# A change to a kernel

A Trainium2 kernel in raw Bass. Each change is traced through the code before it is run; then its result is given, and at the end why.

## The inputs

From the reference program:

~~~python
D_MODEL = 1024
BATCH = 1
SEQ = 1024
DEPTH = 1
MIX_WIDTH = D_MODEL
ATTN_WIDTH = MIX_WIDTH // 2
RET_WIDTH = MIX_WIDTH - ATTN_WIDTH
HEAD_DIM = 64
N_Q_HEADS = ATTN_WIDTH // HEAD_DIM
N_KV_HEADS = 2
GQA_GROUP = N_Q_HEADS // N_KV_HEADS
WINDOW = 128
BLOCK = 128
RET_HEADS = 4
RET_DK = RET_WIDTH // RET_HEADS
RET_DV = RET_WIDTH // RET_HEADS
CHUNK = 128
D_FF = 4 * D_MODEL
EPS = 1e-6
NEG_INF = -1e30
IN_SPLITS = (ATTN_WIDTH, N_KV_HEADS * HEAD_DIM, N_KV_HEADS * HEAD_DIM, RET_HEADS * RET_DK, RET_HEADS * RET_DK, RET_HEADS * RET_DV, RET_WIDTH)
IN_WIDTH = ATTN_WIDTH + 2 * N_KV_HEADS * HEAD_DIM + 2 * RET_HEADS * RET_DK + RET_HEADS * RET_DV + RET_WIDTH
kernel_name = 'hybrid_swa_sink_retention_adaln_block'
_drawn_inputs = setup_inputs
def setup_inputs(seed: int = 0) -> dict:
    key = jax.random.key(seed)
    ks = jax.random.split(key, 14)
    f32 = jnp.float32
    def normal(k, shape, scale):
        return jax.random.normal(k, shape, f32) * scale
    return {
        'x': normal(ks[0], (BATCH, SEQ, D_MODEL), 1.0),
        'c': normal(ks[1], (BATCH, D_MODEL), 1.0),
        'norm1_g': 1.0 + normal(ks[2], (DEPTH, D_MODEL), 0.05),
        'norm2_g': 1.0 + normal(ks[3], (DEPTH, D_MODEL), 0.05),
        'w_ada': normal(ks[4], (DEPTH, D_MODEL, 6 * D_MODEL), 0.5 * D_MODEL ** -0.5),
        'b_ada': normal(ks[5], (DEPTH, 6 * D_MODEL), 0.02),
        'w_in': normal(ks[6], (DEPTH, D_MODEL, IN_WIDTH), D_MODEL ** -0.5),
        'q_norm_g': 1.0 + normal(ks[7], (DEPTH, HEAD_DIM), 0.05),
        'k_norm_g': 1.0 + normal(ks[8], (DEPTH, HEAD_DIM), 0.05),
        'sinks': normal(ks[9], (DEPTH, N_Q_HEADS), 0.5),
        'ret_norm_g': 1.0 + normal(ks[10], (DEPTH, RET_WIDTH), 0.05),
        'w_out': normal(ks[11], (DEPTH, MIX_WIDTH, D_MODEL), MIX_WIDTH ** -0.5),
        'w_mlp1': normal(ks[12], (DEPTH, D_MODEL, D_FF), D_MODEL ** -0.5),
        'w_mlp2': normal(ks[13], (DEPTH, D_FF, D_MODEL), D_FF ** -0.5),
    }
def setup_inputs(seed=0):
    import zlib
    import numpy as np
    out = dict(_drawn_inputs(seed))
    spreads = {}
    factors = {'norm1_g': 3.787,
     'q_norm_g': 8.0,
     'k_norm_g': 8.0,
     'sinks': 200.0,
     'ret_norm_g': 7.364,
     'norm2_g': 8.0}
    for name, (base, spread) in spreads.items():
        noise = np.random.default_rng([zlib.crc32(name.encode()), seed]).standard_normal(out[name].shape)
        drawn = base * np.exp(spread * noise) if base else spread * noise
        out[name] = __import__('jax').numpy.asarray(drawn.astype(out[name].dtype))
    for name, factor in factors.items():
        out[name] = (out[name] * factor).astype(out[name].dtype)
    return out
~~~

## The kernel

This version passes the check below. Parts that the changes do not touch are left out, as marked.

~~~python
from contextlib import ExitStack
import concourse.bass as bass
from concourse import mybir
F32 = mybir.dt.float32
F32R = mybir.dt.float32r
ALU = mybir.AluOpType
ACT = mybir.ActivationFunctionType
AX_X = mybir.AxisListType.X
P = 128
D = 1024
S = 1024
KT = D // P
NB = S // P
HALF = 512
# ... lines 15 to 23 left out
N_OUT = D // P
XS = 4
HK = KT // 2
PAIRS = 16
CHUNK_PAIRS = 4
CHUNKS = PAIRS // CHUNK_PAIRS
# ... lines 30 to 34 left out
B11, B21, T2, T1, T3, B22, NT4 = range(7)
A11, A12, S2, S1, S3, S4, A22 = range(7)
# ... lines 37 to 56 left out
UP_SUMS = [("e25", 0), ("c22", 0), ("c11", 1), ("c11", 0), ("c12", 0), ("e25", 1), ("c22", 1), ("c21", 0), ("c12", 1),
           ("c21", 1), ("c11", 2)]
SQUARES = [("b22", 0), ("b11", 0), ("b12", 0), ("b21", 0), ("b22", 1), ("b11", 1), ("b12", 1)]
for _p in range(2, PAIRS):
    _more = _p + 1 < PAIRS
    UP_COPIES += [("e1", _p + 1)] * _more + [("e5", _p), ("e2", _p)]
    UP_SUMS += [("c11", _p + 1)] * _more + [("e25", _p), ("c22", _p), ("c12", _p), ("c21", _p)]
    SQUARES += [("b21", _p - 1)] + [("b11", 2)] * (_p == 2) + [("b11", _p + 1)] * _more + [("b22", _p), ("b12", _p)]
SQUARES += [("b21", PAIRS - 1)]
def count(table, name, p):
# ... lines 67 to 73 stand in the diff
C_W = 1552
V_C, V_BADA, V_N1, V_N2, V_RET, V_QG, V_KG, V_ROWS = 0, 8, 56, 64, 72, 76, 77, 78
def shape_constants():
    import numpy as np
    c = np.zeros((P, C_W), np.float64)
# ... lines 79 to 92 left out
def hybrid_layer(nc, x, c, norm1_g, norm2_g, w_ada, b_ada, w_in, q_norm_g, k_norm_g, sinks,
                 ret_norm_g, w_out, w_mlp1, w_mlp2, consts, x_spill, out):
    ctx = ExitStack()
    with ctx:
        KB = 1024
        BASE = 16512
        ACTS, REG, WTS, TMPB, TMP = BASE, BASE + 64 * KB, BASE + 160 * KB, BASE + 184 * KB, BASE + 200 * KB
        def at(name, shape, off, dt=F32):
            return nc.alloc_sbuf_tensor_at(name, [P] + shape, dt, offset=off)
        act_hi = at("act_hi", [KT, S], ACTS, F32R)
        act_lo = at("act_lo", [KT, S], ACTS + 32 * KB, F32R)
        proj = at("proj", [N_PROJ, S], REG + 8 * KB)
        x1t = at("x1t", [KT, S], REG)
        CMB = {B11: (ACTS, ACTS + 8 * KB), B22: (ACTS + 16 * KB, ACTS + 24 * KB), B21: (ACTS + 32 * KB, ACTS + 40 * KB),
               T3: (ACTS + 48 * KB, ACTS + 56 * KB), T1: (REG + 32 * KB, REG + 40 * KB), T2: (REG + 48 * KB, REG + 64 * KB),
               NT4: (REG + 56 * KB, REG + 72 * KB)}
        cmb_hi = [at(f"cmb_hi{i}", [HK, HALF], CMB[i][0], F32R) for i in range(7)]
        cmb_lo = [at(f"cmb_lo{i}", [HK, HALF], CMB[i][1], F32R) for i in range(7)]
        cmb_f = [at(f"cmb_f{i}", [HK, HALF], CMB[i][1]) for i in range(7)]
        wm_hi = at("wm_hi", [7 * HK, P], REG + 80 * KB, F32R)
        wm_lo = at("wm_lo", [7 * HK, P], WTS + 8 * KB, F32R)
        wm_f = at("wm_f", [7 * HK, P], WTS + 8 * KB)
        RAW = [[[WTS + (4 * o + 2 * l) * KB for l in range(2)] for o in range(2)],
# ... lines 116 to 121 stand in the diff
        w_lo = at("w_lo", [2, KT, P], WTS + 16 * KB, F32R)
        cst = at("cst", [C_W], TMP)
        small = {}
        o = TMP + C_W * 4
        for name, *shape in (("vec", V_ROWS), ("ct", KT), ("ada", 6 * KT), ("a1", KT), ("a2", KT), ("qg8", 1), ("eps", 1),
# ... lines 127 to 191 left out
        def sem(name):
            return ctx.enter_context(nc.semaphore(name))
# ... lines 194 to 205 left out
        s_evp, s_eva, s_evb, s_rel = (sem(n) for n in ("proj_stored", "out_a_added", "out_b_added", "relu_done"))
# ... lines 207 to 232 left out
        s_h2, s_f2, s_act2 = sem("normed2"), sem("normed2_shifted"), sem("normed2_split")
        s_tf, s_th, s_tl = sem("normed2_sums"), sem("normed2_sums_hi"), sem("normed2_sums_split")
        s_rawm = [sem("mlp_raw_loaded_0"), sem("mlp_raw_loaded_1")]
        s_s, s_whm, s_wlm = sem("weight_sums"), sem("mlp_weights_hi"), sem("mlp_weights_split")
# ... lines 237 to 242 stand in the diff
        out_t = out[0].rearrange("(b p) n -> p b n", p=P)
        block = ctx.enter_context(nc.Block())
        def wait(eng, s, v):
            if not isinstance(v, int) or v > 0:
                eng.wait_ge(s, v)
        def wait_used(eng, t):
            if t >= T_A:
                eng.wait_ge(s_mma, 3 if t == T_A else 2 * min(t - T_A + 1, N_OUT))
            elif t >= 0:
                eng.wait_ge(s_mmp, t + 1)
        def n_loads(t):
            return 2 if TQ <= t < TQ + GQA or T_A <= t < T_B else 1
        def loaded(t):
# ... lines 256 to 262 stand in the diff
            return 4 * (w - 1) + 2 * (i == A12)
        def blocks_of(i):
            return slice(HK * i, HK * (i + 1))
        def hi_of(w, i):
# ... lines 267 to 269 left out
        def slot_free(eng, w, i):
            if is_early(w, i):
                eng.wait_ge(s_mmb, N_OUT + early_tile(w, i) + 2)
            elif w:
# ... lines 274 to 290 left out
        def n_c11(p):
            return count(UP_SUMS, "c11", p)
# ... lines 293 to 298 left out
        def n_c21(p):
            return count(UP_SUMS, "c21", p)
        def n_b11(p):
            return count(SQUARES, "b11", p)
        def n_b22(p):
            return count(SQUARES, "b22", p)
        def n_b12(p):
            return count(SQUARES, "b12", p)
# ... lines 307 to 314 stand in the diff
                ("Z", False, 0, 1), ("X", False, 1, 0))
        ACC1 = 0
        NU = NB * NKV
        T_ATT = TQ + GQA
# ... lines 319 to 321 left out
        OUT_A = [(0, 0), (1, 0), (0, 1), (1, 1)] + [(m, half) for m in range(2, N_OUT) for half in range(2)]
        NORM2_UNITS = {N_OUT + 1: 1, N_OUT + 2: 1, N_OUT + 3: 1, N_OUT + 4: 1, N_OUT + 5: 1, N_OUT + 6: 1, N_OUT + 7: 2}
        assert sum(NORM2_UNITS.values()) == KT
        EARLY_HI = {4: [(0, A11), (0, A12)], 5: [(0, S1)], 6: [(0, S2)], 7: [(0, S4)], 8: [(0, S3), (0, A22)],
# ... lines 326 to 330 left out
        def _(sp):
            sp.dma_start(vrow[V_C:V_C + KT, :], c.rearrange("b (t p) -> (b t) p", p=P)).then_inc(s_c, 16)
            sp.dma_start(cst[:, 0:C_BLK], consts[:, 0:C_BLK]).then_inc(s_id, 16)
            for n in range(NB):
                if n >= XS:
                    sp.wait_ge(s_xtp, n - XS + 1)
                    sp.wait_ge(s_ssq, n - XS + 1)
                sp.dma_start(xin[:, n % XS, :], x[0, n * P:(n + 1) * P, :]).then_inc(s_xin[n], 16)
# ... lines 339 to 344 left out
            def load(slot, src, ks=KT):
                sp.dma_start(w_raw[:, slot, 0:ks, :], src).then_inc(s_raw[slot], 16)
            w_ada_k = w_ada[0].rearrange("(b p) n -> p b n", p=P)
            def load_rows(k):
                for j in range(2):
                    sp.dma_start(ada_rows[k][:, :, j, :], w_ada_k[:, :, j * D + k * P:j * D + (k + 1) * P]).then_inc(s_rows[k], 16)
# ... lines 351 to 363 left out
            for t in range(T_M):
                wait(sp, s_wlo, t - 1)
# ... lines 366 to 380 left out
                if t == 1:
                    for k in range(1, KT - 1):
                        load_rows(k)
                    sp.wait_ge(s_xtp, NB)
                    sp.wait_ge(s_ssq, NB)
                    load_rows(KT - 1)
                    sp.dma_start(cst[:, C_BLK:], consts[:, C_BLK:]).then_inc(s_cst, 16)
                if t == T_B + 2:
                    sp.wait_ge(s_mma, 2 * N_OUT)
                    sp.wait_ge(s_rt, NB)
                    sp.wait_ge(s_inn, NB)
                    sp.wait_ge(s_qd, NB - 1)
                    load_pair(0)
            sp.wait_ge(s_wlo, T_M)
            load_pair(1)
            def store(p, sem_done, dst, src):
                q, j = divmod(p, CHUNK_PAIRS)
                sp.dma_start(h_spill[q, dst, :, j, :].rearrange("i p n -> p i n"), stage[:, src, :]).then_inc(sem_done, 16)
            def store_b11(p):
                sp.wait_ge(s_sq, n_b11(p))
                store(p, s_stb11, slice(0, 1), slice(p % 2, p % 2 + 1))
            def store_b22(p):
                sp.wait_ge(s_sq, n_b22(p))
# ... lines 404 to 421 stand in the diff
                sp.wait_ge(s_wlm, SPLIT[p, A22])
                if p == 1:
                    sp.wait_ge(s_s, 4 * p + 4)
                load_pair(p + 2)
                if p == PAIRS - 1:
                    load_in_place(0, T3)
                    load_in_place(0, T2)
# ... lines 429 to 439 stand in the diff
                if p == 2:
                    store_b11(2)
                if p + 1 < PAIRS:
                    store_b11(p + 1)
                    if p == PAIRS - 2:
                        hidden_stored(0)
                        load_in_place(0, B11)
                        load_in_place(0, B21)
                    store_b22(p)
            for i in (B22, NT4):
                load_in_place(0, i)
            for w in range(PAIRS, 2 * PAIRS):
                q, pp = divmod(w - PAIRS, CHUNK_PAIRS)
                if w + 2 < 2 * PAIRS:
                    sp.wait_ge(s_wlm, SPLIT[w, A22])
                    load_pair(w + 2)
                if w == PAIRS + 1:
# ... lines 457 to 464 stand in the diff
                    load_combination(q + 1, B21, early[1])
                if pp == CHUNK_PAIRS - 1 and q + 1 < CHUNKS:
                    for i in (T2, T1, T3, B22, NT4):
                        load_in_place(q + 1, i)
            for i in range(4):
                sp.wait_ge(s_ost, KT - 1 + i)
                m, half = ((6, 0), (7, 1), (6, 1), (7, 0))[i]
                blocks = slice(half * NB // 2, (half + 1) * NB // 2)
                sp.dma_start(out_t[:, blocks, tokens(m)], ost[m][:, blocks, :]).then_inc(s_last, 16)
            sp.wait_ge(s_last, 64)
        @block.gpsimd
        def _(pool):
# ... lines 477 to 498 left out
            for u in range(4 * KT):
                load_ada2(u)
                if 2 <= u < KT + 2:
                    pool.dma_start(x_spill[u - 2], xt[:, u - 2, :]).then_inc(s_spill, 16)
            def back(m):
                pool.dma_start(x1t[:, m, :], x_spill[m]).then_inc(s_back[m], 16)
# ... lines 505 to 512 left out
            def q_decayed(n):
                wait(pool, s_o, n)
# ... lines 515 to 524 left out
            def weight_sum(w, i):
# ... lines 526 to 532 left out
                elif i == S2:
                    pool.wait_ge(s_s, 4 * w + sum_order(w).index(S1) + 1)
                    pool.tensor_tensor(out, s1, a11[:, :, :], ALU.subtract).then_inc(s_s, 1)
                elif i == S4:
                    pool.wait_ge(s_s, 4 * w + sum_order(w).index(S2) + 1)
                    pool.tensor_tensor(out, a12[:, :, :], s2, ALU.subtract).then_inc(s_s, 1)
                else:
                    pool.tensor_tensor(out, a11[:, :, :], a21[:, :, :], ALU.subtract).then_inc(s_s, 1)
# ... lines 541 to 562 left out
        def _(pe):
# ... lines 564 to 581 left out
            for n in range(NB):
                pe.wait_ge(s_xin[n], 16)
                wait(pe, s_xt, n - 1)
# ... lines 585 to 794 left out
            def x1_sums(half):
# ... lines 796 to 798 left out
                wait(pe, s_sd2, half)
# ... lines 800 to 803 left out
            def x1_spread(half):
                pe.wait_ge(s_diag2, half + 1)
                wait(pe, s_h2, half * KT)
                pe.matmul(ps[:, 6, :], ones[:, :], flat(diag2[:, :, :]), start=True, stop=True).then_inc(s_rinv2, 1)
            for b in range(2 * N_OUT):
# ... lines 809 to 811 left out
                if b < 2:
                    pe.wait_ge(s_eva, 2 * N_OUT - 1 + b)
                elif b < 4:
                    pe.wait_ge(s_kdn if b == 2 else s_rvn, NB)
                wait(pe, s_evb, b - 3)
# ... lines 817 to 848 left out
            def first_products(p):
                if p == 0:
                    pe.wait_ge(s_evb, 2 * N_OUT - 2)
# ... lines 852 to 858 left out
                if p == 0:
                    pe.wait_ge(s_evb, 2 * N_OUT)
                if p == AHEAD:
                    pe.wait_ge(s_cd, n_c12(0))
                elif p > AHEAD:
                    pe.wait_ge(s_cd, n_c11(p - 2))
                product(p, A12, up_bank(p, "W"), True, None if p else normed(2))
            def v_free(p):
                if p == 0:
                    pe.wait_ge(s_sd2, 2)
                elif p == 1:
                    pe.wait_ge(s_cd, n_c11(0))
                elif p == 2:
                    pe.wait_ge(s_cd, n_c21(0))
# ... lines 873 to 877 left out
            def y_free(p):
                if p == 0:
                    pe.wait_ge(s_h2, 2 * KT)
                elif p == 1:
                    pe.wait_ge(s_cd, n_c11(1))
                elif p == 2:
                    pe.wait_ge(s_cd, n_c12(1))
                else:
                    pe.wait_ge(s_cd, n_c21(p - 2))
            for p in range(AHEAD):
                first_products(p)
            for p in range(PAIRS):
                if AHEAD <= p + 1 < PAIRS:
                    first_products(p + 1)
                for i in up_order(p):
# ... lines 893 to 898 left out
                    elif i == S2:
                        pe.wait_ge(s_ec, n_e1(p))
                        product(p, S2, up_bank(p, "X"), False, None if p else normed_sums(4))
                    elif i == S4:
                        pe.wait_ge(s_ec, n_e5(p))
                        product(p, S4, up_bank(p, "V"), False, None if p else normed_sums(6))
                    else:
                        pe.wait_ge(s_cd, n_c22(p))
                        product(p, A22, up_bank(p, "Y"), False, None if p else normed_sums(8))
            def turn(m, half, bank):
                for n in range(NB // 2):
                    tr = pe.transpose(ps[:, bank, tokens(n)], x1t[:, m, tokens(half * NB // 2 + n)], ident)
# ... lines 911 to 917 stand in the diff
                d = w - PAIRS
                q, pp = divmod(d, CHUNK_PAIRS)
                e = 7 * d
                def added(n):
# ... lines 922 to 927 left out
                for i, (bank, first, _, _) in enumerate(DOWN):
                    if i in (S2, S3, S4, A22):
                        added(e + {S2: 1, S3: 3, S4: 4, A22: 5}[i])
                    if q == CHUNKS - 1 and pp:
                        if i in (S2, S4):
                            m = 2 * (pp - 1) + (i == S4)
                            added(e - (i == S2))
                            wait(pe, s_ost, m)
# ... lines 936 to 947 left out
        def _(act):
            def split_hi(t, slot, count):
                ks = k_tiles(t)
                act.wait_ge(s_raw[slot], count)
                if t >= T_B:
                    act.activation(wo_hi[:, t - T_B, :, :], w_raw[:, slot, 0:ks, :], ACT.Copy).then_inc(s_whi, 1)
                    return
                if t == 2:
                    act.wait_ge(s_adap, KT - 1)
                    act.activation(we_hi[:, 0, :, :], w_raw[:, 0, :, :], ACT.Copy).then_inc(s_whi, 1)
                    return
                wait_used(act, t - (4 if t == 4 else 2))
                act.activation(w_hi[:, slot, 0:ks, :], w_raw[:, slot, 0:ks, :], ACT.Copy).then_inc(s_whi, 1)
# ... lines 961 to 969 left out
            def rms_copy(half):
                act.wait_ge(s_rbp, half + 1)
                act.activation(rbc[:, HALVES[half]], ps[:, 6 + half, :], ACT.Copy).then_inc(s_rbc, 1)
            def ada_copy(k):
                act.wait_ge(s_adap, k + 1)
                wait(act, s_col, k - 1)
                act.activation(asb[:, k % 2, :], ps[:, 4 + k % 2, 0:2 * P], ACT.Copy).then_inc(s_asb, 1)
# ... lines 977 to 981 left out
            for n in range(NB):
                act.wait_ge(s_xin[n], 16)
                wait(act, s_ssq, n - 1)
# ... lines 985 to 991 left out
            act.activation(vec[:, :], ps[:, 5, 0:V_ROWS], ACT.Copy).then_inc(s_vec, 1)
# ... lines 993 to 1033 left out
            def probs_copy(n):
                b0 = 0 if n else 1
                act.wait_ge(s_pt, n + 1)
                wait(act, s_pv, n)
                act.activation(prt[:, b0:, :, :].rearrange("p b g n -> p (b g n)"),
                               ps[:, 4 + 2 * b0:8, :].rearrange("p b n -> p (b n)"), ACT.Copy).then_inc(s_pe, 1)
# ... lines 1040 to 1047 left out
            for t in range(N_PROJ):
# ... lines 1049 to 1072 left out
                act.activation(proj[:, t, :], bank_pair(t % 2), ACT.Silu if RG <= t < RV else ACT.Copy).then_inc(s_evp, 1)
                if t < T_ATT and t != TV:
                    squares(t)
            def ret_v(n):
                act.wait_ge(s_rt, n + 1)
                wait(act, s_o, n)
                wait(act, s_kv, n)
                act.activation(flat(rvn[:, :, :]), ps[:, 3, :], ACT.Copy).then_inc(s_rvn, 1)
            def ret_hi(n):
                act.wait_ge(s_rvl, n + 1)
                act.activation(act_hi[:, HK:, tokens(n)], rvl[:, :, :], ACT.Copy).then_inc(s_rhi, 1)
            def ret_norm(n):
# ... lines 1085 to 1087 left out
                wait(act, s_ot, n)
# ... lines 1089 to 1114 left out
            def weight_hi(w, i):
                out = hi_of(w, i)
                if i in (A11, A12, A22):
# ... lines 1118 to 1120 left out
                    act.activation(out, raw_of(w)[o][l][:, :, :], ACT.Copy).then_inc(s_whm, 1)
                else:
                    act.wait_ge(s_s, 4 * w + sum_order(w).index(i) + 1)
                    act.activation(out, wm_f[:, blocks_of(i), :], ACT.Copy).then_inc(s_whm, 1)
# ... lines 1125 to 1128 left out
            def norm2_first():
                k = unit[0]
                act.wait_ge(s_h2, unit[0] + 1)
                shifted(cmb_f[T2 if k < HK else NT4][:, k % HK, :])
                shifted(cmb_hi[B11 if k < HK else B21][:, k % HK, :]).then_inc(s_f2, 1)
                unit[0] += 1
            def norm2_second():
                k = unit[0] - KT
                act.wait_ge(s_h2, unit[0] + 1)
                if k < HK:
                    shifted(cmb_f[T3][:, k, :]).then_inc(s_f2, 1)
                else:
                    shifted(cmb_f[B22][:, k - HK, :])
                    shifted(cmb_hi[B22][:, k - HK, :]).then_inc(s_f2, 1)
                unit[0] += 1
            def sums_hi(n, i, part):
                act.wait_ge(s_tf, n)
                if i in (T2, NT4):
                    act.wait_ge(s_pd, PRODUCT[1 if i == T2 else 2, A12])
                h = halves_of(part)
                act.activation(cmb_hi[i][:, h, :], cmb_f[i][:, h, :], ACT.Copy).then_inc(s_th, 1)
            for b in range(2 * N_OUT):
# ... lines 1151 to 1157 left out
                act.wait_ge(s_evb, b + 1)
# ... lines 1159 to 1162 left out
                act.activation(sq2[:, b % 2, :], x1t[:, m, HALVES[half]], ACT.Square).then_inc(s_sq2, 1)
# ... lines 1164 to 1171 left out
            def e1(p):
                act.wait_ge(s_pd, PRODUCT[p, A11])
                if p == 0:
                    act.wait_ge(s_ss2, 2)
                if p >= 2:
                    act.wait_ge(s_tt, 4 * (p - 2) + 1)
                    act.wait_ge(s_stb11, 16 * p)
                act.activation(stage[:, p % 2, :], up_bank(p, "X"), ACT.Copy).then_inc(s_ec, 1)
            def e5(p):
                act.wait_ge(s_pd, PRODUCT[p, S1])
                if p:
                    act.wait_ge(s_tt, 4 * (p - 1) + 3)
                    act.wait_ge(s_stb22, 16 * p)
                act.activation(stage[:, ST_B22, :], up_bank(p, "V"), ACT.Copy).then_inc(s_ec, 1)
            def e2(p):
                act.wait_ge(s_cd, n_e25(p))
                if p:
# ... lines 1189 to 1194 stand in the diff
                act.wait_ge(s_pd, PRODUCT[PAIRS - 1 + CHUNK_PAIRS * q, i])
                for part in range(2):
                    act.activation(cmb_hi[i][:, halves_of(part), :], src[:, halves_of(part), :], ACT.Copy).then_inc(s_ch, 1)
            for _ in range(3):
                norm2_second()
            sums_hi(1, T1, 0)
# ... lines 1201 to 1203 left out
            sums_hi(2, T1, 1)
# ... lines 1205 to 1210 left out
            sums_hi(4, T2, 0)
            sums_hi(6, T2, 1)
            e5(0)
            sums_hi(7, NT4, 0)
            sums_hi(8, NT4, 1)
            e2(0)
            for p in range(PAIRS):
                if p >= 2:
                    weight_hi(p, A22)
                    if p == 2:
# ... lines 1221 to 1228 stand in the diff
                weight_hi(p + 1, S3)
                weight_hi(p + 1, S1)
                if p == 0:
# ... lines 1232 to 1243 stand in the diff
                    combination_hi(0, B21)
            def stage_out(m):
                act.wait_ge(s_ftr, 2 * m + 2)
                if m == 4:
                    act.wait_ge(s_wlm, SPLIT[2 * PAIRS - 1, A22])
                act.activation(ost[m][:, :, :].rearrange("p (h b) n -> p h (b n)", h=2),
                               ps[:, TURN_BANK:TURN_BANK + 2, :], ACT.Copy).then_inc(s_ost, 1)
            for w in range(PAIRS, 2 * PAIRS):
                q, pp = divmod(w - PAIRS, CHUNK_PAIRS)
                more, ends = w + 1 < 2 * PAIRS, pp == CHUNK_PAIRS - 1 and q + 1 < CHUNKS
                weight_hi(w, A22)
# ... lines 1255 to 1258 left out
                if pp == 0:
                    combination_hi(q, B22)
                if ends:
                    combination_hi(q + 1, B11)
                if more:
                    weight_hi(w + 1, A12)
                if pp == 0:
                    combination_hi(q, NT4)
                if ends:
                    combination_hi(q + 1, B21)
                if q == CHUNKS - 1 and pp:
# ... lines 1270 to 1278 stand in the diff
                if more:
                    weight_hi(w + 1, S2)
                if ends:
# ... lines 1282 to 1287 stand in the diff
                act.activation(flat(ost[m][:, half * NB // 2:(half + 1) * NB // 2, :]), ps[:, bank, :],
                               ACT.Copy).then_inc(s_ost, 1)
        @block.vector
        def _(dve):
# ... lines 1292 to 1296 left out
            def split_lo(t, slot):
                ks = k_tiles(t)
                dve.wait_ge(s_whi, t + 1)
                if t >= T_B:
                    m = t - T_B
                    dve.tensor_tensor(wo_lo[:, m, :, :], w_raw[:, slot, 0:ks, :], wo_hi[:, m, :, :].bitcast(F32),
                                      ALU.subtract).then_inc(s_wlo, 1)
                    return
                if t == 2:
                    dve.tensor_tensor(we_lo[:, 0, :, :], w_raw[:, 0, :, :], we_hi[:, 0, :, :].bitcast(F32),
                                      ALU.subtract).then_inc(s_wlo, 1)
                    return
                dve.tensor_tensor(w_lo[:, slot, 0:ks, :], w_raw[:, slot, 0:ks, :], w_hi[:, slot, 0:ks, :].bitcast(F32),
                                  ALU.subtract).then_inc(s_wlo, 1)
# ... lines 1311 to 1362 left out
            def scaled(k, half):
                if k == 0:
                    dve.wait_ge(s_rbc, half + 1)
                wait(dve, s_act1, 2 * (k - 2) + half + 1)
                dve.scalar_tensor_tensor(out=ht1[:, k % 2, HALVES[half]], in0=xt[:, k, HALVES[half]], scalar=a1[:, k:k + 1],
                                         in1=rbc[:, HALVES[half]], op0=ALU.mult, op1=ALU.mult).then_inc(s_t1, 1)
            def modulated_lo(k):
                for half in range(2):
                    dve.wait_ge(s_hi1, 2 * k + half + 1)
                    dve.scalar_tensor_tensor(out=act_lo[:, k, HALVES[half]], in0=ht1[:, k % 2, HALVES[half]],
                                             scalar=ada[:, k:k + 1], in1=act_hi[:, k, HALVES[half]].bitcast(F32),
                                             op0=ALU.add, op1=ALU.subtract).then_inc(s_act1, 1)
# ... lines 1375 to 1378 left out
            for k in range(KT):
                modulation(k)
                scaled(k, 0)
                if k == 0:
                    first_lo(0, slice(0, 1)).then_inc(s_wk, 1)
                scaled(k, 1)
                modulated_lo(k)
                if k == 0:
                    first_lo(1, slice(0, 1)).then_inc(s_wk, 1)
                    first_lo(0, slice(1, KT)).then_inc(s_wlo, 1)
                    first_lo(1, slice(1, KT)).then_inc(s_wlo, 1)
# ... lines 1390 to 1556 left out
            def weight_lo(w, i):
                dve.wait_ge(s_whm, SPLIT[w, i])
                if i in (A11, A12, A22):
                    o, l = ((0, 0), (0, 1), (1, 1))[(A11, A12, A22).index(i)]
                    src = raw_of(w)[o][l][:, :, :]
                else:
                    dve.wait_ge(s_s, 4 * w + sum_order(w).index({S1: S2, S2: S4}.get(i, i)) + 1)
                    src = wm_f[:, blocks_of(i), :]
                dve.tensor_tensor(lo_of(w, i), src, hi_of(w, i).bitcast(F32), ALU.subtract).then_inc(s_wlm, 1)
            unit = [0]
            def normed2():
# ... lines 1568 to 1571 left out
                wait(dve, s_f2, u - 1)
                dve.scalar_tensor_tensor(out=ht2[:, u % 2, :], in0=x1t[:, k, HALVES[half]], scalar=a2[:, k:k + 1],
                                         in1=ps[:, 6, :], op0=ALU.mult, op1=ALU.mult).then_inc(s_h2, 1)
                unit[0] += 1
            def norm2_diag(half):
                dve.wait_ge(s_sd2, half + 1)
                link(dve.reciprocal(rs2[:, half, :], sd2[:, half, :]))
                wait(dve, s_rinv2, half)
                dve.tensor_tensor(diag2[:, :, :], ident.unsqueeze(1).broadcast_to([P, HK, P]),
                                  rs2[:, half, :].unsqueeze(2).broadcast_to([P, HK, P]), ALU.mult).then_inc(s_diag2, 1)
            def norm2_lo(n):
                dve.wait_ge(s_f2, 2 * n + 2)
                i, h = (B11 if n < 2 else B21), halves_of(n % 2)
                dve.tensor_tensor(cmb_lo[i][:, h, :], cmb_f[T2 if n < 2 else NT4][:, h, :], cmb_hi[i][:, h, :].bitcast(F32),
                                  ALU.subtract).then_inc(s_act2, 1)
# ... lines 1587 to 1590 left out
            for b in range(2 * N_OUT):
# ... lines 1592 to 1595 left out
                dve.scalar_tensor_tensor(out=x1t[:, m, HALVES[half]], in0=ps[:, b % 4, :],
                                         scalar=ada[:, 2 * KT + m:2 * KT + m + 1], in1=x1t[:, m, HALVES[half]],
                                         op0=ALU.mult, op1=ALU.add).then_inc(s_evb, 1)
# ... lines 1599 to 1607 left out
            def sums_f(i, part):
                h = halves_of(part)
                t1, t2, t3, b22, nt4 = (cmb_f[c][:, h, :] for c in (T1, T2, T3, B22, NT4))
                if i == T1:
                    dve.wait_ge(s_f2, KT + 2 * part + 2)
                    dve.tensor_tensor(t1, t3, t2, ALU.subtract).then_inc(s_tf, 1)
                elif i == T3:
                    dve.wait_ge(s_f2, KT + HK + 2 * part + 2)
                    dve.tensor_tensor(t3, b22, t3, ALU.subtract).then_inc(s_tf, 1)
                elif i == T2:
                    dve.wait_ge(s_tf, 2 * part + 3)
                    dve.tensor_tensor(t2, t3, t2, ALU.add).then_inc(s_tf, 1)
                else:
                    dve.wait_ge(s_tf, 2 * part + 4)
                    dve.tensor_tensor(nt4, nt4, t2, ALU.subtract).then_inc(s_tf, 1)
            def sums_lo(n, i, part):
                wait(dve, s_th, n)
                h = halves_of(part)
                dve.tensor_tensor(cmb_lo[i][:, h, :], cmb_f[i][:, h, :], cmb_hi[i][:, h, :].bitcast(F32),
                                  ALU.subtract).then_inc(s_tl, 1)
            def c11(p):
                dve.wait_ge(s_pd, PRODUCT[p, A12])
                dve.wait_ge(s_ec, n_e1(p))
                dve.tensor_tensor(stage[:, p % 2, :], up_bank(p, "W"), stage[:, p % 2, :], ALU.add).then_inc(s_cd, 1)
            def e25(p):
                dve.wait_ge(s_pd, PRODUCT[p, S2])
                dve.wait_ge(s_ec, n_e5(p))
                dve.tensor_tensor(stage[:, ST_B22, :], up_bank(p, "X"), stage[:, ST_B22, :], ALU.add).then_inc(s_cd, 1)
            def c22(p):
                dve.wait_ge(s_cd, n_e25(p))
                dve.tensor_tensor(stage[:, ST_B22, :], up_bank(p, "Y"), stage[:, ST_B22, :], ALU.add).then_inc(s_cd, 1)
            def c12(p):
                dve.wait_ge(s_pd, PRODUCT[p, S4])
                dve.wait_ge(s_ec, n_e2(p))
                wait(dve, s_stt, 16 * p)
                dve.tensor_tensor(stage[:, ST_T3, :], up_bank(p, "V"), stage[:, ST_B21, :], ALU.add).then_inc(s_cd, 1)
            def c21(p):
                dve.wait_ge(s_pd, PRODUCT[p, A22])
                dve.tensor_tensor(stage[:, ST_B21, :], up_bank(p, "Y"), stage[:, ST_B21, :], ALU.add).then_inc(s_cd, 1)
            def squared(slot, done):
                dve.wait_ge(s_cd, done)
                dve.scalar_tensor_tensor(out=stage[:, slot, :], in0=stage[:, slot, :], scalar=0.0, in1=stage[:, slot, :],
                                         op0=ALU.max, op1=ALU.mult).then_inc(s_sq, 1)
# ... lines 1651 to 1656 stand in the diff
                dve.tensor_tensor(stage[:, ST_T2, :], b22, stage[:, ST_T1, :], ALU.subtract).then_inc(s_tt, 1)
            def last_sum(p):
                dve.wait_ge(s_sq, n_b21(p))
# ... lines 1660 to 1665 stand in the diff
                h = halves_of(part)
                dve.tensor_tensor(cmb_lo[i][:, h, :], src[:, h, :], cmb_hi[i][:, h, :].bitcast(F32),
                                  ALU.subtract).then_inc(s_clo, 1)
            def both_lo(q, i):
                combination_lo(q, i, 0)
                combination_lo(q, i, 1)
            norm2_diag(1)
            norm2_lo(HK - 1)
            weight_lo(2, A11)
# ... lines 1675 to 1709 left out
            squared(ST_B22, n_c22(0))
            squared(0, n_c11(0))
            weight_lo(1, S2)
            squared(ST_T3, n_c12(0))
            hidden_sums(0)
            weight_lo(1, S4)
            e25(1)
            c22(1)
            c21(0)
            squared(ST_B21, n_c21(0))
# ... lines 1720 to 1725 stand in the diff
            weight_lo(2, S1)
            c12(1)
            squared(ST_T3, n_c12(1))
            weight_lo(2, S2)
            c21(1)
            for p in range(2, PAIRS):
# ... lines 1732 to 1747 stand in the diff
                    squared(ST_B22, n_c22(p))
                    weight_lo(p + 1, S3)
# ... lines 1750 to 1761 stand in the diff
            def last_pair():
                p = PAIRS - 1
                squared(ST_B22, n_c22(p))
                yield
                c12(p)
                yield
                squared(ST_T3, n_c12(p))
                c21(p)
                yield
                hidden_sums(p)
                yield
# ... lines 1773 to 1781 stand in the diff
                                         scalar=ada[:, 5 * KT + m:5 * KT + m + 1], in1=x1t[:, m, HALVES[half]],
                                         op0=ALU.mult, op1=ALU.add).then_inc(s_evd, 1)
            remains = last_pair()
# ... lines 1785 to 1855 stand in the diff
_INS = ["x", "c", "norm1_g", "norm2_g", "w_ada", "b_ada", "w_in", "q_norm_g", "k_norm_g", "sinks", "ret_norm_g",
        "w_out", "w_mlp1", "w_mlp2"]
def kernel(**inputs):
    import numpy as np
# ... lines 1860 to 1869 left out
    args.append(nc.dram_tensor("x_spill", (KT, P, S), F32, kind="Internal").ap())
# ... lines 1871 to 1874 left out
~~~

## The check

Each version is built for the chip and then run in the instruction-level simulator with its race detector on. The run must end, and the outputs must be finite and agree with the reference within bounds. A version can fail by a data race, a semaphore race, a deadlock, NaN or inf, wrong values, a read of memory that it has not written, or a refusal by the build. The simulator fills memory that was never written with NaN and refuses most reads of bytes that still belong to an earlier tile.

## Change 1, to the kernel above

~~~diff
--- before.py
+++ after.py
@@ -67,7 +67,9 @@
     return table.index((name, p)) + 1
 def sum_order(w):
     return (S1, S2, S4, S3) if w == 0 else (S3, S1, S2, S4) if w == 1 else (S1, S3, S2, S4)
-STORED = (B11, B22, T1, T2, T3, B21, NT4)
+STORED = (B11, B22, T1, T3, B21, NT4)
+STORED_SPLIT = (T2,)
+PIECES = (B11, B21, T1, T3, B22, NT4)
 C_ID, C_BLK, C_DIST, C_DEC, C_QDEC, C_KDEC = 0, 128, 256, 512, 1024, 1536
 C_CHUNK = 1540
 C_SLOPE = 1544
@@ -116,6 +118,8 @@
                [[REG + 94 * KB, WTS + 22 * KB], [TMP + KB, TMP + 3 * KB]]]
         raw = [[[at(f"raw{b}{o}{l}", [HK, P], RAW[b][o][l]) for l in range(2)] for o in range(2)] for b in range(2)]
         stage = at("stage", [8, HALF], TMPB)
+        stage_low = at("stage_low", [8, HALF], TMPB, F32R)
+        sums_high = at("sums_high", [len(STORED_SPLIT), HALF], REG + 28 * KB, F32R)
         early = [at(f"early{i}", [HK, HALF], TMPB + 8 * i * KB) for i in range(2)]
         w_raw = at("w_raw", [2, KT, P], WTS)
         w_hi = at("w_hi", [2, KT, P], WTS + 8 * KB, F32R)
@@ -237,6 +241,9 @@
         s_pd, s_ec, s_cd = sem("product_done"), sem("product_copied"), sem("up_sum_done")
         s_sq, s_tt = sem("squares_written"), sem("hidden_sums_written")
         s_stb11, s_stb22, s_stt, s_stb21 = (sem("b11_stored"), sem("b22_stored"), sem("hidden_sums_stored"), sem("b21_stored"))
+        s_hth, s_htl = sem("hidden_sums_hi"), sem("hidden_sums_lo")
+        s_sth, s_stl = sem("hidden_sums_hi_stored"), sem("hidden_sums_lo_stored")
+        s_x1out, s_x1in = sem("x1_tile_spilled"), sem("x1_tile_back")
         s_cl = [sem(f"combination_loaded_{i}") for i in range(7)]
         s_ch, s_clo, s_evd = sem("combination_hi"), sem("combination_split"), sem("down_product_added")
         s_ftr, s_ost = sem("final_transposed"), sem("out_staged")
@@ -256,7 +263,9 @@
             return 16 * sum(n_loads(v) for v in range(t % 2, t + 1, 2))
         def k_tiles(t):
             return HK if T_A <= t < T_M else KT
-        h_spill = nc.dram_tensor("h_spill", (CHUNKS, 7, P, CHUNK_PAIRS, HALF), F32, kind="Internal").ap()
+        h_spill = nc.dram_tensor("h_spill", (CHUNKS, len(STORED), P, CHUNK_PAIRS, HALF), F32, kind="Internal").ap()
+        split_spill = nc.dram_tensor("split_spill", (CHUNKS, 2, len(STORED_SPLIT), P, CHUNK_PAIRS, HALF), F32,
+                                     kind="Internal").ap()
         def is_early(w, i):
             return w in (1, 2) and i in (A11, A12)
         def early_tile(w, i):
@@ -307,8 +316,9 @@
         def n_b21(p):
             return count(SQUARES, "b21", p)
         ST_B22, ST_T1, ST_T2, ST_T3, ST_B21, ST_NT4 = 2, 3, 4, 5, 6, 7
+        SPLIT_SLOTS = slice(ST_T2 + 1 - len(STORED_SPLIT), ST_T2 + 1)
         def piece(q, i, part):
-            return 14 * q + 2 * i + part + 1
+            return 2 * len(PIECES) * q + 2 * PIECES.index(i) + part + 1
         def halves_of(part):
             return slice(2 * part, 2 * part + 2)
         DOWN = (("X", True, 0, 0), ("W", True, 0, 0), ("X", False, 0, 1), ("Z", True, 1, 1), ("X", False, 1, 1),
@@ -404,18 +414,33 @@
                 store(p, s_stb22, slice(1, 2), slice(ST_B22, ST_B22 + 1))
             def store_sums(p):
                 sp.wait_ge(s_tt, 4 * p + 3)
-                store(p, s_stt, slice(2, 5), slice(ST_T1, ST_T3 + 1))
+                store(p, s_stt, slice(2, 4), slice(ST_T1, ST_T3 + 1, 2))
             def store_b21(p):
                 sp.wait_ge(s_tt, 4 * p + 4)
-                store(p, s_stb21, slice(5, 7), slice(ST_B21, ST_NT4 + 1))
+                store(p, s_stb21, slice(len(STORED) - 2, len(STORED)), slice(ST_B21, ST_NT4 + 1))
+            def store_split(p):
+                q, j = divmod(p, CHUNK_PAIRS)
+                sp.wait_ge(s_hth, p + 1)
+                sp.dma_start(split_spill[q, 0, :, :, j, :].rearrange("i p n -> p i n"),
+                             sums_high[:, :, :].bitcast(F32)).then_inc(s_sth, 16)
+                sp.wait_ge(s_htl, p + 1)
+                sp.dma_start(split_spill[q, 1, :, :, j, :].rearrange("i p n -> p i n"),
+                             stage[:, SPLIT_SLOTS, :]).then_inc(s_stl, 16)
             def load_combination(q, i, dst):
                 sp.dma_start(dst[:, :, :], h_spill[q, STORED.index(i)]).then_inc(s_cl[i], 16)
             def load_in_place(q, i):
                 sp.wait_ge(s_pd, PRODUCT[PAIRS - 1 + CHUNK_PAIRS * q, i])
-                load_combination(q, i, cmb_f[i])
+                if i in STORED_SPLIT:
+                    n = STORED_SPLIT.index(i)
+                    sp.dma_start(cmb_hi[i][:, :, :].bitcast(F32), split_spill[q, 0, n]).then_inc(s_cl[i], 16)
+                    sp.dma_start(cmb_lo[i][:, :, :].bitcast(F32), split_spill[q, 1, n]).then_inc(s_cl[i], 16)
+                else:
+                    load_combination(q, i, cmb_f[i])
             def hidden_stored(q):
-                for s in (s_stb11, s_stb22, s_stt, s_stb21):
+                for s in (s_stb11, s_stb22, s_stt, s_stb21, s_sth, s_stl):
                     sp.wait_ge(s, 16 * CHUNK_PAIRS * (q + 1))
+            sp.wait_ge(s_evb, 2 * N_OUT)
+            sp.dma_start(x_spill[KT - 1], x1t[:, KT - 1, :]).then_inc(s_x1out, 16)
             for p in range(PAIRS):
                 if p == PAIRS - 1:
                     load_in_place(0, T1)
@@ -429,11 +454,14 @@
                 if p:
                     store_sums(p - 1)
                     store_b21(p - 1)
+                    if p > 1:
+                        store_split(p - 1)
                 if p == 0:
                     store_b22(0)
                     store_b11(0)
                     continue
                 if p == 1:
+                    store_split(0)
                     store_b22(1)
                     store_b11(1)
                     continue
@@ -457,8 +485,12 @@
                     store_b22(PAIRS - 1)
                     store_sums(PAIRS - 1)
                     store_b21(PAIRS - 1)
+                if w == PAIRS + 2:
+                    store_split(PAIRS - 1)
+                    sp.wait_ge(s_sth, 16 * PAIRS)
+                    sp.dma_start(x1t[:, KT - 1, :], x_spill[KT - 1]).then_inc(s_x1in, 16)
                 if pp == 1 and q + 1 < CHUNKS:
-                    hidden_stored(q + 1 if q else CHUNKS - 1)
+                    hidden_stored(q + 1)
                     if q:
                         sp.wait_ge(s_clo, piece(q, B21, 1))
                     load_combination(q + 1, B11, early[0])
@@ -911,7 +943,10 @@
                 tr.then_inc(s_ftr, 1)
             def hidden_there(q, i):
                 def wait_part(j):
-                    if j % 2 == 0:
+                    if i in STORED_SPLIT:
+                        if j == 0:
+                            pe.wait_ge(s_cl[i], 32 * (q + 1))
+                    elif j % 2 == 0:
                         pe.wait_ge(s_clo, piece(q, i, j // 2))
                 return wait_part
             for w in range(PAIRS, 2 * PAIRS):
@@ -1189,6 +1224,13 @@
                     act.wait_ge(s_tt, 4 * (p - 1) + 4)
                     act.wait_ge(s_stb21, 16 * p)
                 act.activation(stage[:, ST_B21, :], up_bank(p, "X"), ACT.Copy).then_inc(s_ec, 1)
+            def hidden_hi(p):
+                act.wait_ge(s_tt, 4 * p + 3)
+                if p == 0:
+                    act.wait_ge(s_h2, 2 * KT)
+                    act.wait_ge(s_x1out, 16)
+                wait(act, s_sth, 16 * p)
+                act.activation(sums_high[:, :, :], stage[:, SPLIT_SLOTS, :], ACT.Copy).then_inc(s_hth, 1)
             def combination_hi(q, i):
                 act.wait_ge(s_cl[i], 16 * (q + 1))
                 src = early[(B11, B21).index(i)] if q and i in (B11, B21) else cmb_f[i]
@@ -1221,8 +1263,11 @@
                         e1(2)
                     if p + 1 < PAIRS:
                         e1(p + 1)
+                        hidden_hi(p - 1)
                 if p:
                     e5(p)
+                if p == 1:
+                    hidden_hi(0)
                 if p and p + 1 < PAIRS:
                     weight_hi(p + 2, A11)
                     weight_hi(p + 2, A12)
@@ -1232,12 +1277,13 @@
                     weight_hi(1, A22)
                 elif p + 1 < PAIRS:
                     e2(p)
+                else:
+                    hidden_hi(p - 1)
+                if p == PAIRS - 1:
+                    combination_hi(0, T1)
                 weight_hi(p + 1, S2)
-                if p == PAIRS - 1:
-                    combination_hi(0, T2)
                 weight_hi(p + 1, S4)
                 if p == PAIRS - 1:
-                    combination_hi(0, T1)
                     e2(p)
                 if p == PAIRS - 2:
                     combination_hi(0, B11)
@@ -1270,9 +1316,6 @@
                     stage_out(2 * pp - 2)
                 if more:
                     weight_hi(w + 1, S3)
-                if ends:
-                    combination_hi(q + 1, T2)
-                if more:
                     weight_hi(w + 1, S1)
                 if q == CHUNKS - 1 and pp:
                     stage_out(2 * pp - 1)
@@ -1282,6 +1325,8 @@
                     combination_hi(q + 1, T1)
                 if more:
                     weight_hi(w + 1, S4)
+                if w == PAIRS + 1:
+                    hidden_hi(PAIRS - 1)
             for i, (m, half, bank) in enumerate(((6, 0, TURN_BANK), (7, 1, TURN_BANK + 1), (6, 1, LAST_BANK),
                                                   (7, 0, LAST_BANK + 1))):
                 act.wait_ge(s_ftr, 2 * (KT - 2) + i + 1)
@@ -1651,6 +1696,7 @@
             def hidden_sums(p):
                 b11, b12, b22 = stage[:, p % 2, :], stage[:, ST_T3, :], stage[:, ST_B22, :]
                 dve.wait_ge(s_sq, n_b12(p))
+                wait(dve, s_stl, 16 * p)
                 dve.tensor_tensor(stage[:, ST_T1, :], b12, b11, ALU.subtract).then_inc(s_tt, 1)
                 dve.tensor_tensor(stage[:, ST_T3, :], b22, b12, ALU.subtract).then_inc(s_tt, 1)
                 dve.wait_ge(s_tt, 4 * p + 1)
@@ -1660,6 +1706,11 @@
                 dve.wait_ge(s_tt, 4 * p + 3)
                 wait(dve, s_stb21, 16 * p)
                 dve.tensor_tensor(stage[:, ST_NT4, :], stage[:, ST_B21, :], stage[:, ST_T2, :], ALU.subtract).then_inc(s_tt, 1)
+            def hidden_lo(p):
+                dve.wait_ge(s_hth, p + 1)
+                dve.wait_ge(s_tt, 4 * p + 4)
+                dve.tensor_tensor(stage_low[:, SPLIT_SLOTS, :], stage[:, SPLIT_SLOTS, :], sums_high[:, :, :].bitcast(F32),
+                                  ALU.subtract).then_inc(s_htl, 1)
             def combination_lo(q, i, part):
                 dve.wait_ge(s_ch, piece(q, i, part))
                 src = early[(B11, B21).index(i)] if q and i in (B11, B21) else cmb_f[i]
@@ -1720,6 +1771,7 @@
             last_sum(0)
             weight_lo(3, A11)
             weight_lo(3, A12)
+            hidden_lo(0)
             squared(ST_B22, n_c22(1))
             squared(1, n_c11(1))
             weight_lo(2, S3)
@@ -1732,16 +1784,19 @@
                 weight_lo(p, S4)
                 weight_lo(p, A22)
                 hidden_sums(p - 1)
+                squared(ST_B21, n_c21(p - 1))
+                last_sum(p - 1)
+                if p == 2:
+                    c11(2)
+                    squared(0, n_c11(2))
                 if p + 1 < PAIRS:
-                    squared(ST_B21, n_c21(p - 1))
-                    last_sum(p - 1)
-                    if p == 2:
-                        c11(2)
-                        squared(0, n_c11(2))
                     c11(p + 1)
                     squared((p + 1) % 2, n_c11(p + 1))
+                    hidden_lo(p - 1)
                     weight_lo(p + 2, A11)
                     weight_lo(p + 2, A12)
+                else:
+                    both_lo(0, B11)
                 e25(p)
                 c22(p)
                 if p + 1 < PAIRS:
@@ -1750,12 +1805,12 @@
                     c12(p)
                     squared(ST_T3, n_c12(p))
                 else:
-                    both_lo(0, B11)
-                    squared(ST_B21, n_c21(p - 1))
-                    last_sum(p - 1)
                     both_lo(0, B21)
                     weight_lo(p + 1, S3)
                 weight_lo(p + 1, S1)
+                if p + 1 == PAIRS:
+                    hidden_lo(p - 1)
+                    both_lo(0, T1)
                 weight_lo(p + 1, S2)
                 if p + 1 < PAIRS:
                     c21(p)
@@ -1773,9 +1828,13 @@
                 squared(ST_B21, n_c21(p))
                 last_sum(p)
                 yield
+                hidden_lo(p)
+                yield
             def add_product(w, i):
                 bank, _, o, half = DOWN[i]
                 m, e = 2 * ((w - PAIRS) % CHUNK_PAIRS) + o, 7 * (w - PAIRS) + i
+                if (w, i) == (PAIRS + CHUNK_PAIRS - 1, 0):
+                    dve.wait_ge(s_x1in, 16)
                 dve.wait_ge(s_pd, PRODUCT[w, i])
                 wait(dve, s_evd, e)
                 dve.scalar_tensor_tensor(out=x1t[:, m, HALVES[half]], in0=down_bank(w, bank),
@@ -1785,71 +1844,53 @@
             for w in range(PAIRS, 2 * PAIRS):
                 q, pp = divmod(w - PAIRS, CHUNK_PAIRS)
                 more, ends = w + 1 < 2 * PAIRS, pp == CHUNK_PAIRS - 1 and q + 1 < CHUNKS
-                if pp == 0:
-                    if w == PAIRS:
-                        add_product(w, 0)
-                        both_lo(0, T2)
-                        both_lo(0, T1)
-                    combination_lo(q, T3, 0)
-                    add_product(w, 1)
-                    add_product(w, 2)
-                    combination_lo(q, T3, 1)
-                    weight_lo(w, S4)
-                    combination_lo(q, B22, 0)
-                    add_product(w, 3)
-                    combination_lo(q, B22, 1)
-                    weight_lo(w, A22)
-                    add_product(w, 4)
-                    combination_lo(q, NT4, 0)
-                    combination_lo(q, NT4, 1)
-                    weight_lo(w + 1, A11)
-                    add_product(w, 5)
-                    weight_lo(w + 1, A12)
-                    weight_lo(w + 1, S3)
-                    weight_lo(w + 1, S1)
-                    add_product(w, 6)
-                    weight_lo(w + 1, S2)
-                    continue
                 weight_lo(w, S4)
                 weight_lo(w, A22)
+                if pp == 0:
+                    combination_lo(q, T3, 0)
                 add_product(w, 0)
-                if more:
+                if pp == 0:
+                    combination_lo(q, T3, 1)
+                elif more:
                     weight_lo(w + 1, A11)
                 add_product(w, 1)
-                if ends:
+                if pp == 0:
+                    weight_lo(w + 1, A11)
+                    combination_lo(q, B22, 0)
+                elif ends:
                     both_lo(q + 1, B11)
                 elif more:
                     weight_lo(w + 1, A12)
                 add_product(w, 2)
-                if ends:
+                if pp == 0:
+                    combination_lo(q, B22, 1)
+                    weight_lo(w + 1, A12)
+                elif ends:
                     weight_lo(w + 1, A12)
                     both_lo(q + 1, B21)
                 elif w == PAIRS + 1:
                     next(remains)
                 add_product(w, 3)
-                if w == PAIRS + 1:
+                if pp == 0:
+                    both_lo(q, NT4)
+                elif w == PAIRS + 1:
                     next(remains)
                 add_product(w, 4)
                 if w == PAIRS + 1:
                     next(remains)
                 if more:
                     weight_lo(w + 1, S3)
-                if ends:
-                    both_lo(q + 1, T2)
                 add_product(w, 5)
-                if ends:
-                    add_product(w, 6)
-                    weight_lo(w + 1, S1)
-                    weight_lo(w + 1, S2)
-                    add_product(w + 1, 0)
-                    both_lo(q + 1, T1)
-                    continue
                 if w == PAIRS + 1:
                     next(remains)
                 if more:
                     weight_lo(w + 1, S1)
+                if ends:
+                    both_lo(q + 1, T1)
                 add_product(w, 6)
                 if w == PAIRS + 1:
+                    next(remains)
+                if w == PAIRS + 2:
                     next(remains)
                 if more:
                     weight_lo(w + 1, S2)
~~~

### Trace

1. Hunks in order.
- `STORED` loses T2; `STORED_SPLIT = (T2,)`; `PIECES` has six entries.
- New `stage_low` (F32R alias of `stage` at TMPB) and `sums_high` (REG + 28 KB, 2 KB).
- Six semaphores: `s_hth`, `s_htl`, `s_sth`, `s_stl`, `s_x1out`, `s_x1in`.
- `h_spill` shrinks to six entries; `split_spill` is a new DRAM tensor.
- `SPLIT_SLOTS` is added, `piece` renumbered.
- SP: `store_sums` and `store_b21` slices; new `store_split`; `load_in_place` has a split branch; `hidden_stored` waits on two more semaphores; x1 tile 7 is spilled.
- SP calls: `store_split(p - 1)`, `store_split(0)`, and at `w == PAIRS + 2` the last one plus the x1 reload. `hidden_stored(q + 1 if q else CHUNKS - 1)` becomes `hidden_stored(q + 1)`.
- PE: `hidden_there` waits on `s_cl` for T2.
- ACT: `hidden_hi`, its calls, and reordered `combination_hi`.
- DVE: `hidden_sums` waits on `s_stl`; `hidden_lo`; reordered loops; `s_x1in` wait.

2. Slices. `SPLIT_SLOTS` is slice(4, 5), slot `ST_T2`. `slice(ST_T1, ST_T3 + 1, 2)` is slots 3 and 5, stored at 2:4, which are T1, T3 in the new `STORED`. `store_b21` writes 4:6 from slots 6, 7: B21, NT4. The shapes agree.

3. Does `sums_high` collide with live data? `x1t` is at REG, 4 KB per tile, so tile 7 is REG + 28 to 32 KB. The first write, `hidden_hi(0)`, waits `s_h2` at 2*KT (all `normed2` reads) and `s_x1out` at 16 (spill landed). The spill follows `sp.wait_ge(s_evb, 2 * N_OUT)`, so tile 7 is final. The squares of tile 7 feed the sums behind `s_h2`. This closes.

4. Restoring tile 7. At w = 18 SP runs `store_split(15)`, which waits `s_htl` at 16 (last read of `sums_high` by DVE), then `s_sth` at 256. Then it reloads `x_spill[7]`; the spill write is ordered through `s_x1out`, ACT, `s_hth`, SP. The first `add_product` of tile 7 has pp = 3, w = 19, and its i = 0 call waits `s_x1in`. The counts meet.

5. Reuse of slot 4 and `sums_high` across pairs. For p = 5, `hidden_sums(5)` waits `s_stl` at 80, the landing of `store_split(4)`'s second DMA, which followed `s_htl` 5. `hidden_hi(5)` waits `s_tt` at 23, after those, and `s_sth` at 80. `hidden_lo(5)` waits `s_hth` 6 and `s_tt` 24, so `last_sum(5)` has read slot 4. Each store is serialised with its predecessor, so a count of 16 per pair is unambiguous.

6. Does the up loop cycle? At p = 5, ACT runs `e1(6)`, then `hidden_hi(4)`, needing `s_tt` 19 from `hidden_sums(4)`. DVE reaches that early in trip 5, needing `s_stl` 64, which comes from SP trip 4's `store_split(3)`. That needs `hidden_lo(3)` in DVE trip 4. Each dependency points backwards. At p = 1, `hidden_hi(0)` precedes `weight_hi(3, A11)` on ACT, and DVE's `hidden_lo(0)` follows `weight_lo(3, A12)`; no ring. At p = 15, `hidden_hi(14)` precedes the T1 copies and DVE's `hidden_lo(14)` precedes `both_lo(0, T1)`.

7. Piece order. ACT gives B11, B21 at p = 14, T1 at p = 15, then T3, B22, NT4. DVE follows that order, matching `PIECES`. The printed part of ACT does not show T3's call; nothing here contradicts it.

8. T2 loading. Two DMAs of 16 on `s_cl[T2]`, and PE waits 32*(q + 1): both landed. `cmb_hi` T2 is at REG + 48 to 56 KB, `cmb_lo` at 64 to 72 KB, clear of NT4 at 56 to 64 and 72 to 80. Overwriting waits for the previous T2 product. Whether the builder accepts DMA-written bytes, through an F32 bitcast, as F32R matmul operands is not settled by printed lines.

9. The altered wait `hidden_stored(q + 1)`. Which memory did the old argument protect? `early` is `[HK, HALF]` at `TMPB + 8 * i * KB`: 4 * 512 * 4 = 8 KB each. `stage` is `[8, HALF]` at TMPB, 2 KB per slot. So `early[0]` is slots 0 to 3 and `early[1]` is slots 4 to 7. The old q = 0 call was `hidden_stored(3)`, with each store semaphore at 256, so every read of `stage` was finished before the first load into `early`.

10. Run SP at w = 17 (q = 0, pp = 1) in the new code. It issues `store_b22(15)` (slot 2), `store_sums(15)` (slots 3, 5) and `store_b21(15)` (slots 6, 7, after `s_tt` 64). The `w == PAIRS + 2` branch is skipped. Then `hidden_stored(1)` waits each semaphore at 128, which pairs 0 to 7 satisfy long since. `if q:` is false. Then come `load_combination(1, B11, early[0])` and `load_combination(1, B21, early[1])`.

11. Does anything order the stores of pair 15 before those loads? They share the SP queue, but the Trainium skill's DMA page says DMAs on one engine or queue are not ordered and that only the completion semaphore orders them. `s_stb22`, `s_stt` and `s_stb21` at 256 are not waited here. The load into slots 6, 7 is thus unordered with the `store_b21(15)` read of them.

12. Slot 4 is worse. `hidden_hi(15)` on ACT at the end of w = 17 reads slot 4 after only `s_tt` 63 and `s_sth` 240. `hidden_lo(15)`, the sixth `next(remains)`, runs on DVE at w = 18 and writes slot 4 through `stage_low`. `store_split(15)` reads it at w = 18. SP issues the `early[1]` load at w = 17, before `store_split(15)`, with no wait on `s_hth` or `s_htl` 16. So a DMA writes slot 4 while DVE also writes it, with nothing between on any schedule.

13. Later chunks: at w = 21 and 25 `early` holds only its own data, guarded by `s_clo`; `hidden_stored(3)` at w = 25 would be satisfied. The fault is confined to w = 17, yet it is reached in every run.

14. Weighing. The overlap of `early` with `stage` at w = 17 is certain from printed lines, and the detector should report it before corrupted T2 values of pair 15 or B21 of chunk 1 reach an output check. A build refusal over the DMA-loaded F32R operands is a smaller possibility. The forecast is a data race on the `stage` bytes.

Verdict before the run: it fails with a data race (chance of passing: 4 in 100).

### Result

The version read memory that it had not written, or went out of bounds.

~~~text
RuntimeError: Attempt to read data for sbuf tensor stage_85 (id: 42) accessed memory that's potentially conflicting with
  - stage_low_86 (line 103, 
~~~

## Trying a fix

The message, cut after `line 103,`, concerns a read through `stage` of bytes held by its alias `stage_low`. `hidden_lo(0)` writes slot 4 as `stage_low`; after `s_htl`, the second DMA of `store_split(0)` reads `stage[:, SPLIT_SLOTS, :]`. That DMA line sets it off. It must read the writer's tensor; no other printed read has this slip.

Behind it, step 6 misses a ring. SP trip 2 runs `store_split(1)` before `store_b11(2)`; it needs `hidden_hi(1)`, which follows `e1(3)`, waiting for `s_stb11` 48, hence for `store_b11(2)`. Storing b11 first breaks it.

Steps 10 to 12 stand as a third fault. Restoring only the old count would deadlock at w = 17, since `store_split(15)` comes at w = 18; chunk 1's early loads must move there.

~~~diff
--- before.py
+++ after.py
@@ -426,5 +426,5 @@
                 sp.wait_ge(s_htl, p + 1)
                 sp.dma_start(split_spill[q, 1, :, :, j, :].rearrange("i p n -> p i n"),
-                             stage[:, SPLIT_SLOTS, :]).then_inc(s_stl, 16)
+                             stage_low[:, SPLIT_SLOTS, :].bitcast(F32)).then_inc(s_stl, 16)
             def load_combination(q, i, dst):
                 sp.dma_start(dst[:, :, :], h_spill[q, STORED.index(i)]).then_inc(s_cl[i], 16)
@@ -455,5 +455,5 @@
                     store_sums(p - 1)
                     store_b21(p - 1)
-                    if p > 1:
+                    if p > 2:
                         store_split(p - 1)
                 if p == 0:
@@ -468,4 +468,5 @@
                 if p == 2:
                     store_b11(2)
+                    store_split(1)
                 if p + 1 < PAIRS:
                     store_b11(p + 1)
@@ -490,6 +491,6 @@
                     sp.wait_ge(s_sth, 16 * PAIRS)
                     sp.dma_start(x1t[:, KT - 1, :], x_spill[KT - 1]).then_inc(s_x1in, 16)
-                if pp == 1 and q + 1 < CHUNKS:
-                    hidden_stored(q + 1)
+                if pp == (1 if q else 2) and q + 1 < CHUNKS:
+                    hidden_stored(q + 1 if q else CHUNKS - 1)
                     if q:
                         sp.wait_ge(s_clo, piece(q, B21, 1))
~~~

The low half is read through the tensor that wrote it. `store_b11(2)` now precedes `store_split(1)`, so `e1(3)` can finish. At w = 18 all six store semaphores reach 256 before `early` is loaded; `combination_hi(1, B11)` needs it only at w = 19. `hidden_lo(15)` needs nothing that SP issues later. What remains is an ordering in left-out lines, or the DMA-loaded F32R operands of T2. A pass is likely. Chance of passing: 77 in 100.

The patched version passed the check.

The run confirms that reading `stage_low` ends the refusal; the ring and the `early` overlap follow from the code, as no run tested those hunks alone (chip not run). The first hunk changes only a name, so the program does the same there and only the check is quieted; the others change the order and cure the ring and the overlap. It gives up one pair's lead for chunk 1's early loads. `hidden_lo` could instead write `stage` through a bitcast, leaving `store_split`'s read alone.

## Why change 1 failed

The rule is the check's own: the simulator refuses most reads of bytes that still belong to another tile, whatever the semaphores order. Before the change no printed line wrote a slot of `stage` through an F32R alias. By the code only the checker objects to this pair: the bytes are the same, and `sp.wait_ge(s_htl, p + 1)` orders the store after the write (chip not run).

The trace in hindsight. Step 1 called `stage_low` an "F32R alias of `stage` at TMPB", and no later step asked under which name slot 4 is read after `hidden_lo`. Steps 5 and 12 checked only semaphores and bytes.

Steps 10 and 12 hold as a separate fault, which the run did not reach. Step 11's reason is too broad: within one ring a later packet's write does come after an earlier packet's read, and the stores and the loads both spread the same 128 partitions over the engines, which leaves slot 4 of step 12 as the fault. The patched version lacks it: its last hunk puts the first load into `early` after `store_split(PAIRS - 1)` and behind `hidden_stored(CHUNKS - 1)`.

Step 14 forecast that fault, though the name fault comes some sixteen pair trips earlier. Step 12's "while" should read "unordered with".

Step 6 tested p = 5 and p = 1 but not p = 2, where its claim that each dependency points backwards is false. By the code that ring would have deadlocked the version one trip after the refusal, well before w = 17.

To carry over. When a change adds a second tensor over live bytes, list for each write to those bytes, through either tensor, the name used by the reads that come before the bytes are next written; under this check the two must, for most reads, be the same tensor, however well semaphores order them.
